# A change to a kernel

A Trainium2 kernel in raw Bass. Each change is traced through the code before it is run; then its result is given, and at the end why.

## The inputs

From the reference program:

~~~python
D_MODEL = 1024
BATCH = 1
SEQ = 512
DEPTH = 2
DEC_BATCH = 8
DEC_SEQ = 1
PAST_LEN = 256
PAGE_SIZE = 128
N_EVEN = (DEPTH + 1) // 2
N_ODD = DEPTH // 2
H_A = 4
DK_A = 64
DV_A = 2 * DK_A
Q_BLOCK = 128
H_B = 4
DK_B = 64
DV_B = 128
MLSTM_CHUNK = 128
GATE_CAP = 15.0
D_RNN = 1280
N_BLK = 5
BW = D_RNN // N_BLK
CONV_W = 4
LRU_C = 8.0
D_FF = -(-8 * D_MODEL // (3 * 256)) * 256
ALPHA = (2.0 * DEPTH) ** 0.25
BETA = (8.0 * DEPTH) ** -0.25
ALIBI_SLOPES = np.array([2.0 ** (-8.0 * (h + 1) / H_A) for h in range(H_A)], np.float32)
EVEN_SIZES = [H_A * 2 * DK_A, H_A * 2 * DK_A, H_A * DV_A, H_B * DK_B, H_B * DK_B, H_B * DV_B, H_B * DV_B, H_B, H_B]
EVEN_SPLITS = np.cumsum(EVEN_SIZES)[:-1].tolist()
P_EVEN = sum(EVEN_SIZES)
D_MIX_EVEN = H_A * DV_A + H_B * DV_B
kernel_name = "hybrid_diffattn_mlstm_rglru_decoder_step"
~~~

The reference program's inputs, by name, type and shape:

~~~text
x_prompt: float32 [1, 512, 1024]
x_sample: float32 [8, 1, 1024]
cache_k: float32 [1, 20, 128, 4, 2, 64]
cache_v: float32 [1, 20, 128, 4, 128]
state_C: float32 [1, 8, 4, 128, 64]
state_n: float32 [1, 8, 4, 64]
state_m: float32 [1, 8, 4]
state_h: float32 [1, 8, 1280]
state_conv: float32 [1, 8, 3, 1280]
page_table: int32 [8, 2]
c_prompt: float32 [1, 1024]
c_sample: float32 [8, 1024]
w_ada: float32 [2, 1024, 6144]
b_ada: float32 [2, 6144]
ln_g: float32 [2, 2, 1024]
ln_b: float32 [2, 2, 1024]
w_in_even: float32 [1, 1024, 3080]
w_out_even: float32 [1, 1024, 1024]
lam: float32 [1, 4, 64]
attn_norm_g: float32 [1, 128]
mlstm_norm_g: float32 [1, 4, 128]
b_i: float32 [1, 4]
b_f: float32 [1, 4]
w_in_odd: float32 [1, 1024, 2560]
w_out_odd: float32 [1, 1280, 1024]
conv_w: float32 [1, 4, 1280]
conv_b: float32 [1, 1280]
w_a: float32 [1, 5, 256, 256]
b_a: float32 [1, 1280]
w_x: float32 [1, 5, 256, 256]
b_x: float32 [1, 1280]
lru_lambda: float32 [1, 1280]
w_ffn_in: float32 [2, 1024, 5632]
w_ffn_out: float32 [2, 2816, 1024]
~~~

## The kernel

This version passes the check below. Parts that the changes do not touch are left out, as marked.

~~~python
from contextlib import ExitStack
import math
import numpy as np
import concourse.bass as bass
from concourse import mybir
F32 = mybir.dt.float32
F32R = mybir.dt.float32r
I32 = mybir.dt.int32
ACT = mybir.ActivationFunctionType
ALU = mybir.AluOpType
AX = mybir.AxisListType
P = 128
D = 1024
KD = D // P
# ... lines 15 to 32 left out
LAM_INIT = 0.2
BIG = 1e30
# ... lines 35 to 41 stand in the diff
def constants():
    c = np.zeros((P, C_END), np.float32)
# ... lines 44 to 55 left out
    for r in range(9):
        for j in range(4):
            c[32 * j + r, C_ADA + r] = 1.0
# ... lines 59 to 64 left out
def plan():
    st, use, order = {}, {}, []
    def one(*keys):
        for key in keys:
            use[key] = one.g
            one.g += 1
    one.g = 0
    def stage(name, n, k, m, uses):
        s = Stage(name, n, k, m, uses)
        s.c0, s.g0 = stage.c, one.g
        stage.c += n
        one.g += n * uses
        st[name] = s
# ... lines 78 to 100 stand in the diff
        if quarter == 0 and 1 <= h <= H:
            one(("mN", h - 1), ("mC", h - 1))
        if s < 16:
            if quarter == 0:
                one(("bc", h))
# ... lines 106 to 118 stand in the diff
    for t in range(8):
        one(("rb", t))
    stage("eout", 4, 8, 256, 2)
    one(("lnm", 0), ("lnq", 0))
    def ffn(l):
        for hf in range(2):
            stage(f"fi{l}{hf}", 11, 8, 256, 2)
            stage(f"fo{l}{hf}", 8, 11, 128, 1)
        one(("lnm", 2 * l + 1), ("lnq", 2 * l + 1))
    ffn(0)
    stage("oinx", 5, 8, 256, 2)
    stage("wax", 5, 4, 256, 4)
    stage("oing", 5, 8, 256, 2)
    one("osA", "osB")
    stage("oout", 8, 10, 128, 1)
    one(("lnm", 2), ("lnq", 2))
    ffn(1)
    one(*[("ty", i) for i in range(4)], "tys")
    return st, use, order
# ... lines 138 to 147 stand in the diff
        for c in range(s.c0, s.c0 + s.n):
            chunk_stage[c] = s
    n_chunks = len(chunk_stage)
    def is_ada(c):
        return chunk_stage[c].name[:3] == "ada"
    split_chunks = [c for c in range(n_chunks) if not is_ada(c)]
    split_index = {c: i for i, c in enumerate(split_chunks)}
    def chunk_last_use(c):
        s = chunk_stage[c]
        return s.g0 + (c - s.c0 + 1) * s.uses - 1
# ... lines 158 to 160 left out
    with ExitStack() as ctx:
# ... lines 162 to 165 left out
        raw = [sb(f"raw{i}", [P, SLOT]) for i in range(NRAW)]
        whi = [sb(f"whi{i}", [P, SLOT], F32R) for i in range(NSPLIT)]
        wlo = [sb(f"wlo{i}", [P, SLOT], F32R) for i in range(NSPLIT)]
        xT = sb("xT", [P, KD, 2, HT])
        cn = sb("cn", [P, C_END])
        modT = [sb(f"modT{l}", [P, 48, 9]) for l in range(2)]
        G9 = sb("G9", [P, 4, KD, 9])
        B9 = sb("B9", [P, 4, KD, 9])
        lnT = sb("lnT", [P, KD, 8])
        lnA = sb("lnA", [P, KD, 8])
        OT = sb("OT", [P, KR, 40])
        sp8 = sb("sp8", [P, 4, KR])
        bT = sb("bT", [P, 101])
# ... lines 179 to 194 left out
        cF = nc.alloc_sbuf_tensor_at("cF", [P, KD, 32], F32, offset=base)
# ... lines 196 to 210 left out
        UH, UL = at("UH", [P, KD, 2, HT], O_U, F32R), at("UL", [P, KD, 2, HT], O_U + 8 * HTB, F32R)
# ... lines 212 to 218 left out
        def am(name, shape, off, dt=F32):
            n = 4
            for x in shape[1:]:
                n *= x
            assert O_M + off + n <= O_L + 12 * HTB, name
            return at(name, shape, O_M + off, dt)
        vtok = am("vtok", [P, 4, 512], 0)
        bkv = am("bkv", [P, 4, 768], 8192)
        stok = am("stok", [P, 2048], 8192)
        rowc = am("rowc", [P, 2, SEQ], 29440)
        acol = am("acol", [P, 4, H], 33536)
        gst = sml[:, 16:24]
        ncT = am("ncT", [P, 1], 33632)
        wl = am("wl", [P, 4], 33664)
        kw = am("kw", [P, 4, DK], 33696)
        Cst = am("Cst", [P, H, DK], 53152)
        nst = am("nst", [P, H, DK], 54176)
        cmB = [am(f"cmB{i}", [P, 2, 512], 36768 + i * 4096) for i in range(2)]
        PTall = am("PT", [P, 1280], 20480)
        Ex = [am("Ex0", [P, 512], 25600), am("Ex1", [P, 512], 34720)]
        pt_off = [0, 512, 896, 1152]
        PT = [PTall[:, pt_off[i]:pt_off[i] + 512 - i * P] for i in range(4)]
        rows = am("rows", [P, 6, 2, HT], 36768)
        ktok = am("ktok", [P, 4, 512], 20480)
        Sb = [at(f"Sb{i}", [P, 2, 512], 8 * HTB + i * 4096) for i in range(2)]
# ... lines 244 to 250 stand in the diff
        stoks = am("stok_split", [P, 2, 1024], 16384, F32R)
        Vp = [at(f"Vp{i}", [P, NPG, 512], 6 * HTB + i * 4096) for i in range(4)]
        Vp += [am(f"Vp{4 + i}", [P, NPG, 512], i * 4096) for i in range(2)]
        Vp += [am(f"Vp{6 + i}", [P, NPG, 512], 16384 + i * 4096) for i in range(2)]
        qbc = am("qbc", [P, NS, 256], 24576)
        rmb = [am(f"rmb{i}", [P, 2, HT], 24576 + i * HTB) for i in range(2)]
        kbc = am("kbc", [P, NS, 256], 33280)
        Cs = am("Cs", [P, NS, 256], 41472)
        O_S = 49664
        Sc = am("Sc", [P, NPG, 64], O_S)
        Pq = am("Pq", [P, 257], O_S + 512)
        s8 = am("s8", [P, 64], O_S + 1568)
        CqS = am("CqS", [P, NS, H], O_S + 1824)
        wTs = am("wTs", [P, 3, 32], O_S + 1952)
        pks = am("pks", [P, NS, 16], O_S + 2336)
        Comb = am("Comb", [P, 32], O_S + 2848)
        sm8 = am("sm8", [P, 96], O_S + 2976)
        np8 = am("np8", [P, 512], O_S + 3360)
        t32 = am("t32", [P, 2, 32], O_S + 5408)
        cfac = am("cfac", [P, 2, 32], O_S + 5664)
        rsS = am("rsS", [P, 8, 2, HS], O_S + 5920)
# ... lines 272 to 294 left out
        raw_loaded = [sem(f"raw_loaded{i}") for i in range(NRAW)]
        hi_done, lo_done = sem("hi_done"), sem("lo_done")
        filled = sem("psum_filled")
        freed = [sem(f"psum_freed{i}") for i in range(NGRP)]
# ... lines 299 to 334 left out
        def ps(g):
            return psum[g % NGRP]
        def wait_filled(eng, g):
            eng.wait_ge(filled, g + 1)
        def free(ins, g):
            ins.then_inc(freed[g % NGRP], 1)
        def chain(eng, s):
            n = [0]
            def link(ins):
                n[0] += 1
                ins.then_inc(s, 1)
                eng.wait_ge(s, n[0])
# ... lines 347 to 356 left out
            return ps(g)[:, :, 0:HT]
# ... lines 358 to 364 stand in the diff
                return a["w_out_even"][0].rearrange("(k p) (c m) -> c p k m", p=P, m=256)
# ... lines 366 to 406 left out
        def raw_free(sp, gc, it=None):
# ... lines 408 to 411 left out
            if is_ada(old):
                t = chunk_stage[old]
                wait_filled(sp, mod_use(t, old - t.c0))
# ... lines 415 to 417 left out
        def _(sp):
            def load(s, c, it=None):
                gc = s.c0 + c
                slot = gc % NRAW
                raw_free(sp, gc, it)
                v = weight_view(s)
                if s.name[:2] == "fi":
                    src = v[bass.ds(c + it * NRAW, 1)].rearrange("a p k g m -> (a p) k g m") if it is not None else v[c]
                    dst = raw[slot][:].rearrange("p (k g m) -> p k g m", k=8, g=2)
                    for g in range(2):
                        sp.dma_start(dst[:, :, g], src[:, :, g]).then_inc(raw_loaded[slot], 16)
                else:
                    src = v[bass.ds(c + it * NRAW, 1)].rearrange("a p k m -> (a p) k m") if it is not None else v[c]
                    dst = raw[slot][:, 0:s.k * s.m].rearrange("p (k m) -> p k m", m=s.m)
                    kh = s.k // 2
                    sp.dma_start(dst[:, 0:kh], src[:, 0:kh]).then_inc(raw_loaded[slot], 16)
                    sp.dma_start(dst[:, kh:], src[:, kh:]).then_inc(raw_loaded[slot], 16)
            sp.dma_start(cn[:], a["consts"]).then_inc(consts_loaded, 16)
            for s in order:
                if s.name == "gate":
                    gc = s.c0
                    raw_free(sp, gc)
                    dst = raw[gc % NRAW][:, 0:64].rearrange("p (k g m) -> p k g m", k=8, g=2)
                    src = a["w_in_even"][0][:, E_COLS:E_COLS + 8].rearrange("(k p) (g m) -> p k g m", p=P, g=2)
                    for g in range(2):
                        sp.dma_start(dst[:, :, g], src[:, :, g]).then_inc(raw_loaded[gc % NRAW], 16)
                    continue
                if s.name == "wax":
                    for b in range(s.n):
                        gc = s.c0 + b
                        raw_free(sp, gc)
                        dst = raw[gc % NRAW][:, 0:1024].rearrange("p (g k m) -> p g k m", g=2, m=256)
                        for g, w in enumerate(("w_a", "w_x")):
                            sp.dma_start(dst[:, g], a[w][0, b].rearrange("(k p) m -> p k m", p=P)).then_inc(raw_loaded[gc % NRAW], 16)
# ... lines 452 to 457 stand in the diff
                    sp.dma_start(xtok[:], a["x_prompt"][0].rearrange("(b p) d -> p b d", p=P)).then_inc(x_loaded, 16)
                bodies = 0 if is_ada(s.c0) else (s.n - peel) // NRAW
                if bodies > 1:
                    with sp.Fori(0, bodies) as it:
                        for c in range(NRAW):
                            load(s, peel + c, it=it)
                    peel += bodies * NRAW
                for c in range(peel, s.n):
                    load(s, c)
                if s.name == "eout":
# ... lines 468 to 475 left out
        def _(pool):
# ... lines 477 to 483 left out
            pool.memset(cF[:], 0.0).then_inc(memset_done, 1)
# ... lines 485 to 587 left out
            for r in range(4):
                ln_sums(r)
                ln_center(r)
                if r == 1:
# ... lines 592 to 607 left out
                    for t in range(KR):
# ... lines 609 to 611 left out
                        else:
                            pool.wait_ge(freed[(s.g0 + t) % NGRP], (s.g0 + t) // NGRP + 1)
# ... lines 614 to 622 left out
        def middle_act(act, link, hi):
# ... lines 624 to 681 left out
            def unit_wT(u):
# ... lines 683 to 685 left out
                if u >= 2:
# ... lines 687 to 693 stand in the diff
                if s_ < 16:
# ... lines 695 to 702 left out
            hi(ada.c0 + ada.n)
            hi(ada.c0 + ada.n + 1)
# ... lines 705 to 708 left out
            nc.scalar.activation(selr[0:NS], cn[0:NS, C_SEL:C_SEL + NS * P], ACT.Identity).then_inc(tok_hi, 1)
# ... lines 710 to 758 left out
        use_gate = st["gate"].g0
        @block.scalar
        def _(act):
            link = chain(act, act_step)
            def hi(c):
                if c >= n_chunks or is_ada(c):
                    return
                s = chunk_stage[c]
                act.wait_ge(raw_loaded[c % NRAW], 32 * (c // NRAW + 1))
                w = split_index[c]
                if w >= NSPLIT:
                    wait_filled(act, chunk_last_use(split_chunks[w - NSPLIT]))
                if s.name == "gate":
                    src = raw[c % NRAW][:, 0:64].rearrange("p (k g m) -> p k g m", k=8, g=2)
                    dst = whi[w % 2][:, 0:1024].rearrange("p (k g m) -> p k g m", k=8, m=32)[:, :, 0:2, 0:4]
                    ins = nc.scalar.activation(dst, src, ACT.Identity)
                else:
                    f = chunk_floats(c)
                    ins = nc.scalar.activation(whi[w % 2][:, 0:f], raw[c % NRAW][:, 0:f], ACT.Identity)
                ins.then_inc(hi_done, 1)
                settled(act, hi_done)
# ... lines 780 to 788 left out
            g = use["tc"]
# ... lines 790 to 797 stand in the diff
                    if r >= 0 and q < 4 and t % 2:
# ... lines 799 to 801 left out
                        nc.scalar.activation(tok(ub[t % 2]), tok(nb[t % 2]), ACT.Identity, scale=G9[:, q, t, 0:1],
                                             bias=B9[:, q, t, 0:1]).then_inc(ut_ready, 1)
# ... lines 804 to 808 left out
                    if r >= 0:
                        act.wait_ge(n_ready, 8 * r + t + 1)
                        lt = lnT if r == 3 else lnA
# ... lines 812 to 825 left out
            def ffn(l):
                for hf in range(2):
                    s = st[f"fi{l}{hf}"]
                    for c in range(s.n):
                        k = (2 * l + hf) * KH + c
                        g = s.g0 + 2 * c
# ... lines 832 to 917 left out
            for t in range(KR):
# ... lines 919 to 925 left out
                if t == 5:
                    hi(s.c0 + 2)
# ... lines 928 to 935 left out
            hi(s.c0 + 3)
            for t in range(KR):
                if t >= 4 and t % 2 == 0:
                    hi(s.c0 + t // 2 + 2)
                g = s.g0 + t
# ... lines 941 to 954 left out
            for c in range(s.n):
                if c >= 1:
                    squares(2, c - 1)
                hi(s.c0 + c + 2)
            squares(2, KD - 1)
            ln_sqrt(2)
# ... lines 961 to 967 stand in the diff
            v.tensor_scalar(sml[0:4, 8:9], bgi[0:4, 0:1], 1.0 / 15.0, None, ALU.mult).then_inc(dve_q, 1)
# ... lines 969 to 982 left out
            one_row = ones[0:4, 0:1].broadcast_to([4, HALF])
# ... lines 984 to 992 left out
                                 rowc[0:4, 0].rearrange("p (a b) -> p a b", a=2), ALU.add))
# ... lines 994 to 1004 stand in the diff
            dve.wait_ge(freed[g % NGRP], g // NGRP + 1)
# ... lines 1006 to 1011 left out
            def scores(u):
# ... lines 1013 to 1017 left out
                dist = cn[:, C_DIST + 512 - n:C_DIST + 512].unsqueeze(1).broadcast_to([P, 2, n])
# ... lines 1019 to 1050 left out
            def state_keys(h):
# ... lines 1052 to 1054 left out
                v.tensor_tensor(kw[:], bkv[:, :, 512 + h * DK:512 + (h + 1) * DK],
                                wl[:].unsqueeze(2).broadcast_to([P, 4, DK]), ALU.mult).then_inc(pt_ready, 1)
                settled(dve, pt_ready)
            def head_end(h):
# ... lines 1059 to 1071 left out
                dve.wait_ge(freed[g % NGRP], g // NGRP + 1)
                v.memset(sml[:, 10:11], 0.0).then_inc(for_pe, 1)
# ... lines 1074 to 1084 stand in the diff
                    head_end(h - 1)
                if s_ >= 2:
                    outputs(s_ - 2)
                if s_ < 16:
# ... lines 1089 to 1105 stand in the diff
                free(v.tensor_copy(stok[0:NS, i * 1024:(i + 1) * 1024], ps(g)[0:NS].rearrange("p a b -> p (a b)")), g)
# ... lines 1107 to 1113 stand in the diff
                            stoks[0:NS, 0].bitcast(F32).rearrange("p (a c) -> p a c", a=2), ALU.subtract).then_inc(tok_lo, 1)
            settled(dve, tok_lo)
            for b in range(NS):
# ... lines 1117 to 1120 left out
                free(v.tensor_tensor(Kp[b % 2][:], Kp[b % 2][:], ps(g)[:, 0:1, :].broadcast_to([P, NPG, 512]), ALU.mult), g)
# ... lines 1122 to 1131 left out
            sel8 = cn[0:NS, C_SEL:C_SEL + 1024].rearrange("p (b m) -> p b m", b=8)
            link(v.tensor_tensor(s8[0:NS, 0:64].rearrange("p (b r) -> p b r", b=8), sel8[:, :, 0:8],
                                 sm8[0:NS, 40:48].unsqueeze(1).broadcast_to([NS, 8, 8]), ALU.mult))
            v.scalar_tensor_tensor(Comb[0:64], cn[0:64, C_COMB + 32:C_COMB + 64], neglam[0:64, 0:1],
                                   cn[0:64, C_COMB:C_COMB + 32], ALU.mult, ALU.add).then_inc(for_pe, 1)
# ... lines 1137 to 1140 left out
            free(v.scalar_tensor_tensor(Pq[0:64, 0:256], cn[0:64, C_DROW:C_DROW + 256], cn[0:64, C_SLOPE:C_SLOPE + 1],
# ... lines 1142 to 1249 left out
        def _(dve):
            link = chain(dve, dve_step)
            v = nc.vector
            def lo(c):
                if c >= n_chunks or is_ada(c):
                    return
                s = chunk_stage[c]
                w = split_index[c]
                dve.wait_ge(hi_done, w + 1)
                if s.name == "gate":
                    src = raw[c % NRAW][:, 0:64].rearrange("p (k g m) -> p k g m", k=8, g=2)
                    vh = whi[w % 2][:, 0:1024].rearrange("p (k g m) -> p k g m", k=8, m=32)[:, :, 0:2, 0:4]
                    vl = wlo[w % 2][:, 0:1024].rearrange("p (k g m) -> p k g m", k=8, m=32)[:, :, 0:2, 0:4]
                    ins = v.tensor_tensor(vl, src, vh.bitcast(F32), ALU.subtract)
                else:
                    f = chunk_floats(c)
                    ins = v.tensor_tensor(wlo[w % 2][:, 0:f], raw[c % NRAW][:, 0:f], whi[w % 2][:, 0:f].bitcast(F32),
                                          ALU.subtract)
                ins.then_inc(lo_done, 1)
                dve.wait_ge(lo_done, w + 1)
# ... lines 1270 to 1275 left out
            def setup_dve():
# ... lines 1277 to 1287 left out
                link(v.tensor_copy(lnT[:], rv[:, :, 8:16]))
# ... lines 1289 to 1295 left out
            def decay_and_lambda():
# ... lines 1297 to 1310 left out
                link(v.tensor_scalar(sp8[:, 3], sp8[:, 0], -8.0, None, ALU.mult))
# ... lines 1312 to 1354 stand in the diff
                    dve.wait_ge(uhi_ready, 8 * q + t + 1)
                    v.tensor_tensor(UL[:, t], ub[t % 2][:], UH[:, t].bitcast(F32), ALU.subtract).then_inc(ulo_ready, 1)
                    settled(dve, ulo_ready)
                for t in range(KD):
# ... lines 1359 to 1370 left out
                    link(v.tensor_tensor(stmp[:], smpl(n), G9[:, q, t, 1:9].rearrange("p (a b) -> p a b", a=2), ALU.mult))
                    if r < 0 or t % 2 == 0:
                        v.tensor_scalar(tok(ub[t % 2]), tok(n), G9[:, q, t, 0:1], B9[:, q, t, 0:1], ALU.mult, ALU.add)
                    v.tensor_tensor(smpl(ub[t % 2]), stmp[:], B9[:, q, t, 1:9].rearrange("p (a b) -> p a b", a=2),
# ... lines 1375 to 1378 left out
                if q < 4:
                    low(KD - 1)
                if r < 0:
                    link(v.tensor_scalar(xT[:], xT[:], ALPHA, None, ALU.mult))
            def residual(r, t, g, last):
                gt = modT[r // 2][:, (3 * (r % 2) + 2) * 8 + t]
                x = xT[:, t]
                wait_filled(dve, g)
                link(v.tensor_tensor(stmp[:], ps(g)[:, :, HALF:HT], gt[:, 1:9].rearrange("p (a b) -> p a b", a=2), ALU.mult))
                free(v.scalar_tensor_tensor(tok(x), ps(g)[:, :, 0:HALF], gt[:, 0:1], tok(x), ALU.mult, ALU.add), g)
# ... lines 1389 to 1415 left out
            def ffn(l):
                for hf in range(2):
                    s = st[f"fi{l}{hf}"]
                    for c in range(s.n):
# ... lines 1420 to 1428 left out
                        if c < s.n - 1:
                            lo(s.c0 + c + 2)
# ... lines 1431 to 1433 left out
                    lo(s.c0 + s.n + 1)
                    s = st[f"fo{l}{hf}"]
                    for c in range(s.n):
                        residual(2 * l + 1, c, s.g0 + c, hf == 1)
                        if hf == 0 or c < s.n - 1:
                            lo(s.c0 + c + 2)
# ... lines 1440 to 1443 left out
            for c in range(s.n):
                for m in range(2):
                    t, g = 2 * c + m, s.g0 + 2 * c + m
# ... lines 1447 to 1453 left out
                lo(s.c0 + c + 2)
            lo(st["gate"].c0 + 2)
            g = use["lam"]
# ... lines 1457 to 1463 stand in the diff
                    residual(0, 2 * c + m, s.g0 + 2 * c + m, True)
                if c < s.n - 1:
                    lo(s.c0 + c + 2)
# ... lines 1467 to 1470 left out
            def per_tile(col, n=NS):
                return OT[:, :, col:col + 1].broadcast_to([P, KR, n])
# ... lines 1473 to 1477 left out
            for c in range(s.n):
                for m in range(2):
                    t = 2 * c + m
                    g = s.g0 + t
# ... lines 1482 to 1492 left out
                lo(s.c0 + c + 2)
# ... lines 1494 to 1496 left out
            for b in range(st["wax"].n):
                lo(st["wax"].c0 + b + 2)
# ... lines 1499 to 1526 left out
            for t in range(KR):
                if t == 7:
                    lo(s.c0 + 6)
# ... lines 1530 to 1543 left out
            for c in range(s.n):
                residual(2, c, s.g0 + c, True)
                if c < s.n - 1:
                    lo(s.c0 + c + 2)
# ... lines 1548 to 1562 left out
            g = use["tys"]
# ... lines 1564 to 1570 stand in the diff
            begin(use["lam"])
# ... lines 1572 to 1587 stand in the diff
                for i in range(4):
                    T.transpose(ps(g)[:, 0, i * P:(i + 1) * P], blk(16 + i, tb), ident)
# ... lines 1590 to 1598 stand in the diff
            for tb in range(4):
                ins = T.transpose(ps(g)[:, 0, 4 * tb:4 * tb + 4], rows[0:4, 4, tb // 2, (tb % 2) * P:(tb % 2 + 1) * P], ident[0:4, 0:4])
            done(ins)
            g = use["gs"]
            begin(g)
            T.transpose(ps(g)[0:NS, 0, 0:4], rows[0:4, 5, 0, 0:8], ident[0:4, 0:4])
            done(T.transpose(ps(g)[0:NS, 0, 4:8], rows[0:4, 5, 0, 8:16], ident[0:4, 0:4]))
            def head_rows(h):
                g = use[("bc", h)]
                begin(g)
                sel = cn[0:4, C_SEL + h * P:C_SEL + (h + 1) * P]
                for j in range(2):
                    ins = T.matmul(ps(g)[:, j], sel, rowc[0:4, j], start=True, stop=True)
                done(ins)
            def head_scores(h, s_):
                p0 = 64 * (h % 2)
                g = use[("mS", h, s_)]
                begin(g)
# ... lines 1617 to 1621 left out
                done(ins)
            def head_sums(h):
                g = use[("mN", h)]
                begin(g)
# ... lines 1626 to 1646 left out
            def scores(u):
                h, i = u // 4, u % 4
                g = use[("S", u)]
                begin(g)
# ... lines 1651 to 1656 left out
                done(ins)
            def transposes(u):
                g = use[("T", u)]
                begin(g)
# ... lines 1661 to 1663 left out
                done(ins)
            def pv(u):
                h, i = u // 4, u % 4
                g = use[("PV", u)]
                begin(g)
                gt = use[("T", u)]
                pe.wait_ge(freed[gt % NGRP], gt // NGRP + 1)
# ... lines 1671 to 1673 left out
                done(ins)
            scores(0)
            for s_ in range(STEPS):
# ... lines 1677 to 1679 left out
                if s_ < 16:
                    if quarter == 0:
                        head_rows(h)
# ... lines 1683 to 1695 stand in the diff
                begin(g)
                for i, t in enumerate(tiles):
                    ins = T.transpose(ps(g)[0:NS, i // 4, (i % 4) * P:(i % 4 + 1) * P], smp[:, t], ident)
                done(ins)
            pe.wait_ge(for_store, 5)
            pe.wait_ge(tok_lo, 1)
            for b in range(NS):
                g = use[("qb", b)]
                begin(g)
# ... lines 1705 to 1708 left out
                done(ins)
            g = use["rms"]
            begin(g)
            for t in range(8):
                pe.wait_ge(rm_sq, t + 1)
                for hf in range(2):
                    ins = T.matmul(ps(g)[0:8, hf, 0:HALF], cn[:, C_SELV + 8 * t:C_SELV + 8 * t + 8], rsq[t % 2][:, hf, 0:HALF],
# ... lines 1716 to 1718 left out
            done(ins)
            g = use["st"]
            begin(g)
# ... lines 1722 to 1724 left out
            done(T.matmul(ps(g)[0:64, 1, 0:1], s8[0:NS, 0:64], ones[0:NS, 0:1], start=True, stop=True))
            g = use["wT"]
            begin(g)
# ... lines 1728 to 1734 left out
            for b in range(NS):
                pe.wait_ge(past_v[b], 32)
                for h in range(H):
                    for pg in range(NPG):
                        col = 4 * b + h
# ... lines 1740 to 1767 left out
        def _(pe):
            T = nc.tensor
            def begin(g, it=None, per=0):
                if g >= NGRP:
                    pe.wait_ge(freed[g % NGRP], g // NGRP if it is None else g // NGRP + it * per)
            def done(ins):
                ins.then_inc(filled, 1)
            def products(s, c, xh, xl, it=None):
                w = split_index[s.c0 + c]
                pe.wait_ge(lo_done, w + 1 if it is None else w + 1 + it * NRAW)
# ... lines 1778 to 1789 left out
            def gemm(name, xh, xl, ready, n_ready):
                s = st[name]
                slot = split_index[s.c0] % 2
# ... lines 1793 to 1795 left out
                for k in range(s.k):
                    pe.wait_ge(ready, n_ready + k + 1)
                    for m in range(s.uses):
                        g = s.g0 + m
                        wc = slice(k * s.m + m * P, k * s.m + (m + 1) * P)
                        for w, x in ((whi, xh), (whi, xl), (wlo, xh)):
                            for hf in range(2):
                                ins = T.matmul(ps(g)[:, hf, 0:HT], w[slot][:, wc], x[:, k, hf],
                                               start=(k == 0 and w is whi and x is xh), stop=(k == s.k - 1 and w is wlo))
                        if k == s.k - 1:
                            done(ins)
                bodies = (s.n - 1) // NRAW
                c0 = 1
                if bodies > 1:
                    with pe.Fori(0, bodies) as it:
                        for c in range(c0, c0 + NRAW):
                            products(s, c, xh, xl, it)
                    c0 += bodies * NRAW
# ... lines 1814 to 1822 left out
            begin(use["tc"])
            done(rows_to_cols(use["tc"], CR, 9, KD))
            begin(use["tb"])
            rows_to_cols(use["tb"], BR, 96, 1)
            done(rows_to_cols(use["tb"], NR, 5, 1, 96))
            def setup_pe():
                pe.wait_ge(x_loaded, 16)
                for tb in range(4):
                    g = use[("tx", tb)]
                    begin(g)
                    for k in range(KD):
                        ins = T.transpose(ps(g)[:].rearrange("p a (b c) -> p (a b) c", c=P)[:, k],
                                          xtok[:, tb, k * P:(k + 1) * P], ident)
                    done(ins)
                pe.wait_ge(small_loaded, 16 * N_SMALL)
                begin(use["ra"])
# ... lines 1839 to 1881 stand in the diff
                for key, acc, _, _, n in both:
                    g = use[(key, r)]
                    begin(g)
# ... lines 1885 to 1887 left out
                for key, _, last, ready, _ in both:
# ... lines 1889 to 1892 left out
                    done(ins)
# ... lines 1894 to 1902 left out
            for b in range(s.n):
# ... lines 1904 to 1906 left out
                for r in range(4):
                    g = s.g0 + 4 * b + r
                    begin(g)
                    for k in range(2):
                        w0 = (r // 2) * 512 + k * 256 + (r % 2) * P
                        wc = slice(w0, w0 + P)
                        for wt, x in ((whi, XH), (whi, XL), (wlo, XH)):
                            for hf in range(2):
                                ins = T.matmul(ps(g)[:, hf, 0:HT], wt[w % 2][:, wc], x[:, 2 * b + k, hf],
                                               start=(k == 0 and wt is whi and x is XH), stop=(k == 1 and wt is wlo))
# ... lines 1917 to 1957 left out
    arrays, ins = {}, {}
# ... lines 1959 to 1961 left out
        ins[name] = nc.dram_tensor(f"in_{name}", arr.shape, mybir.dt.from_np(arr.dtype), kind="ExternalInput").ap()
# ... lines 1963 to 1966 left out
~~~

## The check

Each version is built for the chip and then run in the instruction-level simulator with its race detector on. The run must end, and the outputs must be finite and agree with the reference within bounds. A version can fail by a data race, a semaphore race, a deadlock, NaN or inf, wrong values, a read of memory that it has not written, or a refusal by the build. The simulator fills memory that was never written with NaN and refuses most reads of bytes that still belong to an earlier tile.

## Change 1, to the kernel above

~~~diff
--- before.py
+++ after.py
@@ -35,7 +35,7 @@
 EPS = 1e-5
 NRAW, NSPLIT, NGRP = 4, 2, 4
 SLOT = 2048
-STEPS, ADA_EARLY = 18, 6
+STEPS, NA, NB, NB_EARLY = 18, 8, 20, 4
 C_ID, C_MASK, C_DIST, C_SEL, C_COMB, C_SLOPE, C_DROW, C_ADA = 0, 128, 640, 1152, 2176, 2240, 2241, 2498
 C_SELV = 2507
 C_END = 2571
@@ -78,23 +78,18 @@
         order.append(s)
     stage.c = 0
     one("tc", "tb")
-    stage("ada0", 24, 8, 256, 2)
+    stage("ada0", NA, 8, 256, 2)
     one(*[("tx", i) for i in range(4)], "ra", "to")
     stage("ein", 12, 8, 256, 2)
     stage("gate", 1, 8, 128, 1)
     one("lam")
-    stage("ada1", 24, 8, 256, 0)
-    def mod(c):
-        one(("mod", c))
-        if c >= 1:
-            one(("sel", c - 1))
+    stage("adaB", 2 * NB, 8, 256, 0)
     for i in range(4):
-        one(("kv", i))
-        mod(i)
+        one(("kv", i), ("mod", i))
+        if i >= 1:
+            one(("sel", i - 1))
     for i in range(4):
         one(("bkv", i))
-        if i < ADA_EARLY - 4:
-            mod(4 + i)
     one("acol", "gs", ("S", 0))
     for s in range(STEPS):
         h, quarter = s // 4, s % 4
@@ -106,13 +101,15 @@
             one(("mS", h, quarter))
         if s >= 2:
             one(("PV", s - 2))
-        one(("mod", ADA_EARLY + s))
+        if NB_EARLY + s < NB:
+            one(("mod", NB_EARLY + s))
         if s < 15:
             one(("S", s + 1))
         if 1 <= s < 17:
             one(("T", s - 1))
-        one(("sel", ADA_EARLY + s - 1))
-    one(("sel", 23), "stokA", "stokB")
+        if NB_EARLY + s <= NB:
+            one(("sel", NB_EARLY + s - 1))
+    one("stokA", "stokB")
     for b in range(NS):
         one(("qb", b))
     one("rms", "st", "wT", "pvs", "pk", "rmsS")
@@ -138,10 +135,8 @@
 def trunk(nc, a, o):
     st, use, order = plan()
     def mod_use(s, c):
-        return use[("mod", c)] if s.name == "ada1" else s.g0 + (2 * c - 1 if c else 0)
+        return use[("mod", c // 2)] if s.name == "adaB" else s.g0 + (2 * c - 1 if c else 0)
     def sel_use(s, c):
-        if s.name == "ada1":
-            return use[("sel", c)]
         return s.g0 + (2 * c + 2 if c < s.n - 1 else 2 * c + 1)
     chunk_stage = {}
     for s in order:
@@ -244,7 +239,7 @@
         Wb = [am(f"Wb{i}", [P, 512], 44960 + i * 2048) for i in range(2)]
         wTb = [am(f"wTb{i}", [P, 512], 49056 + i * 2048) for i in range(2)]
         st8 = [am(f"st8{i}", [P, 8], 55200 + i * 32) for i in range(2)]
-        modrow = am("modrow", [P, 2, 256], 56192)
+        modrow = am("modrow", [P, 512], 56192)
         rsq = [at(f"rsq{i}", [P, 2, HT], (4 + i) * HTB) for i in range(2)]
         selr = at("selr", [P, NS * P], 6 * HTB + 4 * 4096, F32R)
         Kp = [am(f"Kp{i}", [P, NPG, 512], i * 4096) for i in range(2)]
@@ -358,7 +353,9 @@
         def weight_view(s):
             n = s.name
             if n[:3] == "ada":
-                return a["w_ada"][int(n[3])].rearrange("(k p) (c m) -> c p k m", p=P, m=256)
+                both = [a["w_ada"][l].rearrange("(k p) (c m) -> c p k m", p=P, m=256) for l in range(2)]
+                first = 0 if n == "ada0" else NA
+                return [both[c // 24][c % 24] for c in range(first, first + s.n)]
             if n == "ein":
                 return a["w_in_even"][0][:, 0:E_COLS].rearrange("(k p) (c m) -> c p k m", p=P, m=256)
             if n == "eout":
@@ -452,6 +449,8 @@
                     continue
                 turn = s.c0 > 0 and is_ada(s.c0 - 1) != is_ada(s.c0)
                 peel = min(s.n, NRAW) if s.c0 == 0 or turn else 0
+                if is_ada(s.c0) and s.c0 > 0:
+                    peel = s.n
                 for c in range(peel):
                     load(s, c)
                 if s.c0 == 0:
@@ -687,7 +686,7 @@
                     wait_filled(act, use[("PV", u - 2)])
                 free(nc.scalar.activation(wTb[u % 2][:, 0:n], ps(g)[:, 0, 0:n], ACT.Identity), g)
                 act.wait_ge(freed[g % NGRP], g // NGRP + 1)
-            ada = st["ada1"]
+            ada = st["adaB"]
             act.wait_ge(for_store, 1)
             for s_ in range(STEPS):
                 h, quarter = s_ // 4, s_ % 4
@@ -790,8 +789,8 @@
             wait_filled(act, g)
             free(nc.scalar.activation(cF[:, :, 0:9], ps(g)[:, 0, 0:72].rearrange("p (k c) -> p k c", c=9), ACT.Identity), g)
             act.wait_ge(freed[g % NGRP], g // NGRP + 1)
-            hi(24)
-            hi(25)
+            hi(NA)
+            hi(NA + 1)
             def split_u(q):
                 r = q - 1
                 for t in range(KD):
@@ -961,7 +960,7 @@
             split_u(3)
             ffn(1)
             split_u(4)
-        def middle_dve(dve, link, lo, modulation_rows, select, modulation_sums):
+        def middle_dve(dve, link, lo, pair_rows, pair_select, scale_and_shift, gate_plus_one):
             v = nc.vector
             v.tensor_copy(smp[:, 0:20].rearrange("p t (a b) -> p t a b", a=2), proj[:, 0:20, :, HALF:HT]).then_inc(for_pe, 1)
             settled(dve, for_pe)
@@ -994,11 +993,10 @@
             link(v.tensor_copy(rows[0:4, 5, 0, 0:8].rearrange("p (a b) -> p a b", a=2), smpl(rows[0:4, 0])))
             v.tensor_copy(rows[0:4, 5, 0, 8:16].rearrange("p (a b) -> p a b", a=2), smpl(x_f)).then_inc(for_pe, 1)
             settled(dve, for_pe)
-            ada = st["ada1"]
-            for c in range(ADA_EARLY):
-                modulation_rows(ada, c)
-                if c >= 1:
-                    select(ada, c - 1)
+            for d in range(NB_EARLY):
+                if d >= 1:
+                    pair_select(d - 1)
+                pair_rows(d)
             g = use["acol"]
             wait_filled(dve, g)
             free(v.tensor_copy(acol[:], ps(g)[:, 0, 0:16].rearrange("p (a b) -> p a b", a=4)), g)
@@ -1074,11 +1072,9 @@
                 settled(dve, for_pe)
             for s_ in range(STEPS):
                 h, quarter = s_ // 4, s_ % 4
-                c = ADA_EARLY + s_
+                d = NB_EARLY + s_
                 if s_ < 16:
                     scores(s_)
-                if s_ >= 1:
-                    select(ada, c - 2)
                 if 1 <= s_ < 17:
                     weights(s_ - 1)
                 if quarter == 0 and 1 <= h <= H:
@@ -1089,17 +1085,18 @@
                     decayed(s_)
                     if quarter == 3:
                         state_keys(h)
-                modulation_rows(ada, c)
-            lo(ada.c0 + ada.n)
-            lo(ada.c0 + ada.n + 1)
+                if d <= NB:
+                    pair_select(d - 1)
+                if d < NB:
+                    pair_rows(d)
+            lo(st["eout"].c0)
+            lo(st["eout"].c0 + 1)
             v.memset(sml[:, 10:11], 0.0).then_inc(for_store, 1)
             settled(dve, for_store)
             v.memset(sml[:, 10:11], 0.0).then_inc(region_q, 1)
             settled(dve, region_q)
             v.memset(sml[:, 10:11], 0.0).then_inc(for_store, 1)
             settled(dve, for_store)
-            select(ada, 22)
-            select(ada, 23)
             for i, key in enumerate(("stokA", "stokB")):
                 g = use[key]
                 wait_filled(dve, g)
@@ -1107,7 +1104,12 @@
                 dve.wait_ge(freed[g % NGRP], g // NGRP + 1)
                 v.memset(sml[:, 10:11], 0.0).then_inc(for_store, 1)
                 settled(dve, for_store)
-            modulation_sums(1)
+            gate_plus_one(0, 0)
+            scale_and_shift(1)
+            gate_plus_one(0, 1)
+            for j in range(2):
+                scale_and_shift(2 + j)
+                gate_plus_one(1, j)
             dve.wait_ge(tok_hi, 2)
             v.tensor_tensor(stoks[0:NS, 1].rearrange("p (a c) -> p a c", a=2),
                             stok[0:NS].rearrange("p (a c) -> p a c", c=512)[:, 0:4:3],
@@ -1312,43 +1314,58 @@
                 link(v.tensor_tensor(lamr[0:1, 260:261], lamr[0:1, 259:260], lamr[0:1, 258:259], ALU.subtract))
                 v.tensor_scalar(neglr[0:1], lamr[0:1, 260:261], -LAM_INIT, None, ALU.add).then_inc(for_pe, 1)
                 settled(dve, for_pe)
-            def select(s, c):
+            def select(c):
+                s = st["ada0"]
                 g = sel_use(s, c)
-                l = int(s.name[3])
                 wait_filled(dve, g)
-                b = bT[:, l * 48 + 2 * c:l * 48 + 2 * c + 2].unsqueeze(2).broadcast_to([P, 2, 9])
-                free(v.tensor_tensor(modT[l][:, 2 * c:2 * c + 2], ps(g)[:, 0, 0:18].rearrange("p (r c) -> p r c", c=9),
+                b = bT[:, 2 * c:2 * c + 2].unsqueeze(2).broadcast_to([P, 2, 9])
+                free(v.tensor_tensor(modT[0][:, 2 * c:2 * c + 2], ps(g)[:, 0, 0:18].rearrange("p (r c) -> p r c", c=9),
                                      b, ALU.add), g)
                 dve.wait_ge(freed[g % NGRP], g // NGRP + 1)
-            def modulation_rows(s, c):
-                g = mod_use(s, c)
+            def modulation_rows(c):
+                g = mod_use(st["ada0"], c)
                 wait_filled(dve, g)
-                free(v.tensor_copy(modrow[:, c % 2], ps(g)[:, 0, 0:256]), g)
-                dve.wait_ge(freed[g % NGRP], g // NGRP + 1)
-            def modulation_sums(l):
-                for j in range(2):
-                    q = 2 * l + j
-                    r = q - 1
-                    sc, sh, gt = (modT[l][:, (3 * j + i) * 8:(3 * j + i + 1) * 8] for i in (1, 0, 2))
-                    link(v.tensor_scalar(G9[:, q], sc, 1.0, None, ALU.add))
-                    link(v.tensor_scalar(gt, gt, 1.0, None, ALU.add))
-                    if r < 0:
-                        link(v.tensor_copy(B9[:, q], sh))
-                    else:
-                        lb = lnT[:, :, 4 + r:5 + r].broadcast_to([P, KD, 9])
-                        lg = lnT[:, :, r:r + 1].broadcast_to([P, KD, 9])
-                        link(v.tensor_tensor(B9[:, q], G9[:, q], lb, ALU.mult))
-                        link(v.tensor_tensor(B9[:, q], B9[:, q], sh, ALU.add))
-                        link(v.tensor_tensor(G9[:, q], G9[:, q], lg, ALU.mult))
-            for c in range(24):
-                modulation_rows(st["ada0"], c)
+                free(v.tensor_copy(modrow[:, (c % 2) * 256:(c % 2 + 1) * 256], ps(g)[:, 0, 0:256]), g)
+                dve.wait_ge(freed[g % NGRP], g // NGRP + 1)
+            def pair_rows(d):
+                g = use[("mod", d)]
+                wait_filled(dve, g)
+                free(v.tensor_copy(modrow[:], ps(g)[:, 0]), g)
+                dve.wait_ge(freed[g % NGRP], g // NGRP + 1)
+            def pair_select(d):
+                g = use[("sel", d)]
+                l, c = (NA + 2 * d) // 24, (NA + 2 * d) % 24
+                wait_filled(dve, g)
+                b = bT[:, l * 48 + 2 * c:l * 48 + 2 * c + 4].unsqueeze(2).broadcast_to([P, 4, 9])
+                free(v.tensor_tensor(modT[l][:, 2 * c:2 * c + 4], ps(g)[:, 0, 0:36].rearrange("p (r c) -> p r c", c=9),
+                                     b, ALU.add), g)
+                dve.wait_ge(freed[g % NGRP], g // NGRP + 1)
+            def part(q, i):
+                l, j = q // 2, q % 2
+                return modT[l][:, (3 * j + i) * 8:(3 * j + i + 1) * 8]
+            def gate_plus_one(l, j):
+                gt = part(2 * l + j, 2)
+                link(v.tensor_scalar(gt, gt, 1.0, None, ALU.add))
+            def scale_and_shift(q):
+                r = q - 1
+                link(v.tensor_scalar(G9[:, q], part(q, 1), 1.0, None, ALU.add))
+                if r < 0:
+                    link(v.tensor_copy(B9[:, q], part(q, 0)))
+                else:
+                    lb = lnT[:, :, 4 + r:5 + r].broadcast_to([P, KD, 9])
+                    lg = lnT[:, :, r:r + 1].broadcast_to([P, KD, 9])
+                    link(v.tensor_tensor(B9[:, q], G9[:, q], lb, ALU.mult))
+                    link(v.tensor_tensor(B9[:, q], B9[:, q], part(q, 0), ALU.add))
+                    link(v.tensor_tensor(G9[:, q], G9[:, q], lg, ALU.mult))
+            for c in range(NA):
+                modulation_rows(c)
                 if c >= 1:
-                    select(st["ada0"], c - 1)
-            select(st["ada0"], 23)
-            lo(24)
-            lo(25)
+                    select(c - 1)
+            select(NA - 1)
+            lo(NA)
+            lo(NA + 1)
             setup_dve()
-            modulation_sums(0)
+            scale_and_shift(0)
             def make_u(q):
                 r = q - 1
                 def low(t):
@@ -1457,7 +1474,7 @@
             wait_filled(dve, g)
             free(v.tensor_copy(neglam[:], ps(g)[:, 0, 0:1]), g)
             dve.wait_ge(freed[g % NGRP], g // NGRP + 1)
-            middle_dve(dve, link, lo, modulation_rows, select, modulation_sums)
+            middle_dve(dve, link, lo, pair_rows, pair_select, scale_and_shift, gate_plus_one)
             s = st["eout"]
             for c in range(s.n):
                 for m in range(2):
@@ -1564,7 +1581,7 @@
             wait_filled(dve, g)
             v.tensor_copy(ysamp[0:NS], ps(g)[0:NS].rearrange("p a b -> p (a b)")).then_inc(out_ready, 1)
             settled(dve, out_ready)
-        def middle_pe(pe, begin, done, mod_products, mod_select):
+        def middle_pe(pe, begin, done, pair_products, pair_select):
             T = nc.tensor
             def blk(t, tb, lo_=0, hi_=P):
                 return proj[lo_:hi_, t, tb // 2, (tb % 2) * P:(tb % 2 + 1) * P]
@@ -1572,16 +1589,15 @@
             pe.wait_ge(for_pe, 1)
             done(T.matmul(ps(use["lam"])[:, 0, 0:1], ones[0:1, :], neglr[0:1], start=True, stop=True))
             pe.wait_ge(evac, 24)
-            ada = st["ada1"]
             for tb in range(4):
                 g = use[("kv", tb)]
                 begin(g)
                 for i in range(8):
                     ins = T.transpose(ps(g)[:, i // 4, (i % 4) * P:(i % 4 + 1) * P], blk(4 + i, tb), ident)
                 done(ins)
-                mod_products(ada, tb)
+                pair_products(tb)
                 if tb >= 1:
-                    mod_select(ada, tb - 1)
+                    pair_select(tb - 1)
             for tb in range(4):
                 g = use[("bkv", tb)]
                 begin(g)
@@ -1590,9 +1606,6 @@
                 for i in range(2):
                     ins = T.transpose(ps(g)[:, 1, i * P:(i + 1) * P], blk(14 + i, tb), ident)
                 done(ins)
-                if tb < ADA_EARLY - 4:
-                    mod_products(ada, 4 + tb)
-                    mod_select(ada, 3 + tb)
             pe.wait_ge(for_pe, 3)
             g = use["acol"]
             begin(g)
@@ -1683,13 +1696,14 @@
                     head_scores(h, quarter)
                 if s_ >= 2:
                     pv(s_ - 2)
-                mod_products(ada, ADA_EARLY + s_)
+                if NB_EARLY + s_ < NB:
+                    pair_products(NB_EARLY + s_)
                 if s_ < 15:
                     scores(s_ + 1)
                 if 1 <= s_ < 17:
                     transposes(s_ - 1)
-                mod_select(ada, ADA_EARLY + s_ - 1)
-            mod_select(ada, 23)
+                if NB_EARLY + s_ <= NB:
+                    pair_select(NB_EARLY + s_ - 1)
             pe.wait_ge(for_store, 3)
             for key, tiles in (("stokA", list(range(8))), ("stokB", [8, 9, 10, 11, 12, 13, 14, 15])):
                 g = use[key]
@@ -1839,43 +1853,55 @@
                 done(rows_to_cols(use["ra"], RA, 16, KD))
                 begin(use["to"])
                 done(rows_to_cols(use["to"], RO, 40, KR))
-            def mod_products(s, c, it=None):
-                gc = s.c0 + c
-                slot = gc % NRAW
-                landed_ = 32 * (gc // NRAW + 1)
-                pe.wait_ge(raw_loaded[slot], landed_ if it is None else landed_ + it * 32)
-                g = mod_use(s, c)
-                begin(g, it, 2)
+            def packed(g, slot, col):
                 for k in range(KD):
                     j = 32 * (k % 4)
-                    ins = T.matmul(ps(g)[j:j + 32, 0, 0:256], cF[:, k], raw[slot][:, k * 256:(k + 1) * 256],
+                    ins = T.matmul(ps(g)[j:j + 32, 0, col:col + 256], cF[:, k], raw[slot][:, k * 256:(k + 1) * 256],
                                    start=(k < 4), stop=(k >= 4))
+                return ins
+            def mod_products(c):
+                pe.wait_ge(raw_loaded[c % NRAW], 32 * (c // NRAW + 1))
+                g = mod_use(st["ada0"], c)
+                begin(g)
+                done(packed(g, c % NRAW, 0))
+            def mod_select(c):
+                g = sel_use(st["ada0"], c)
+                begin(g)
+                gm = mod_use(st["ada0"], c)
+                pe.wait_ge(freed[gm % NGRP], gm // NGRP + 1)
+                for k in range(2):
+                    col = (c % 2) * 256 + k * P
+                    ins = T.matmul(ps(g)[:, 0, k * 9:(k + 1) * 9], modrow[:, col:col + P], cn[:, C_ADA:C_ADA + 9],
+                                   start=True, stop=True)
                 done(ins)
-            def mod_select(s, c, it=None):
-                g = sel_use(s, c)
-                begin(g, it, 2)
-                gm = mod_use(s, c)
-                pe.wait_ge(freed[gm % NGRP], gm // NGRP + 1 if it is None else gm // NGRP + 1 + it * 2)
-                for k in range(2):
-                    ins = T.matmul(ps(g)[:, 0, k * 9:(k + 1) * 9], modrow[:, c % 2, k * P:(k + 1) * P],
-                                   cn[:, C_ADA:C_ADA + 9], start=True, stop=True)
+            def pair_products(d):
+                g = use[("mod", d)]
+                begin(g)
+                for e in range(2):
+                    gc = st["adaB"].c0 + 2 * d + e
+                    pe.wait_ge(raw_loaded[gc % NRAW], 32 * (gc // NRAW + 1))
+                    ins = packed(g, gc % NRAW, 256 * e)
+                done(ins)
+            def pair_select(d):
+                g = use[("sel", d)]
+                begin(g)
+                gm = use[("mod", d)]
+                pe.wait_ge(freed[gm % NGRP], gm // NGRP + 1)
+                for k in range(4):
+                    ins = T.matmul(ps(g)[:, 0, k * 9:(k + 1) * 9], modrow[:, k * P:(k + 1) * P], cn[:, C_ADA:C_ADA + 9],
+                                   start=True, stop=True)
                 done(ins)
             g = use["tc"]
             pe.wait_ge(freed[g % NGRP], g // NGRP + 1)
-            s = st["ada0"]
-            for c in range(NRAW):
-                mod_products(s, c)
+            for c in range(NA):
+                mod_products(c)
                 if c >= 1:
-                    mod_select(s, c - 1)
-            with pe.Fori(0, s.n // NRAW - 1) as it:
-                for c in range(NRAW, 2 * NRAW):
-                    mod_products(s, c, it)
-                    mod_select(s, c - 1, it)
-            mod_select(s, s.n - 1)
+                    mod_select(c - 1)
+            mod_select(NA - 1)
             setup_pe()
             gemm("ein", UH, UL, ulo_ready, 0)
             products(st["gate"], 0, UH, UL)
-            middle_pe(pe, begin, done, mod_products, mod_select)
+            middle_pe(pe, begin, done, pair_products, pair_select)
             gemm("eout", MH, ML, mix_lo, 0)
             def ln_sums(r):
                 both = (("lnm", accS, xT[:, KD - 1], z_ready, 13), ("lnq", accQ, sqb[(KD - 1) % 2], sq_ready, 14))
~~~

### Trace

**Step 1, the hunks.**
- Constants: `ADA_EARLY` goes; `NA, NB, NB_EARLY = 8, 20, 4` come.
- `plan()`: `ada0` shrinks to 8 chunks. `adaB` has 40 chunks and 20 pairs of uses `("mod", d)`, `("sel", d)`. The step order of PSUM uses changes at both ends.
- `mod_use`, `sel_use`: index by pair.
- `modrow`: `[P, 2, 256]` becomes `[P, 512]`.
- `weight_view`: returns a list of chunk views over both layers.
- SP: `peel = s.n` for the later ada stage.
- ACT: `hi(NA)`, `hi(NA + 1)`, `st["adaB"]`.
- DVE middle: `pair_select(d-1)` before `pair_rows(d)`; sums split into `scale_and_shift` and `gate_plus_one`.
- PE: `packed`, `pair_products`, `pair_select`; the `Fori` over `ada0` goes.

**Step 2, do chunk numbers and slots still meet?** Before: ada0 0–23, ein 24–35, gate 36, ada1 37–60, eout 61. Now: ada0 0–7, ein 8–19, gate 20, adaB 21–60, eout 61. Chunk 8 and chunk 24 both give raw slot 0, and `split_index` of ein's first chunk is still 0. `hi(NA)` and `lo(NA)` name chunk 8. `ada.c0 + ada.n` is 61, which equals `st["eout"].c0`. The split order is unchanged: w = 13 is chunk 61. ACT and DVE name the same chunks.

**Step 3, PSUM phases.** ada0 falls from 48 uses to 16, a difference of 32. The middle falls from 48 to 40, a difference of 8. Both are multiples of `NGRP` = 4, so each later use keeps its slot, and the `Fori` arithmetic of ein and the ffn stages sees the same phase. Inside ada0, g0 = 2: mod0 2, mod1 3, sel0 4, mod7 15, sel6 16, sel7 17. `sel_use` gives 2+14 = 16 for c = 6 and 2+15 = 17 for c = 7, in PE's issue order.

**Step 4, the weights.** `first` is 8 for adaB and the range is 8..47. Entry 0 is layer 0 chunk 8, entry 16 is layer 1 chunk 0, entry 39 is layer 1 chunk 23. The list is only indexed as `v[c]`: `bodies = 0 if is_ada(s.c0)` leaves `it` as None, so `bass.ds` never meets it. ada0 peels 4 and loads 4..7 in the tail loop.

**Step 5, can SP and PE block each other over raw slots?** Chunk 2d+1 of adaB overwrites chunk 2d-3, and `raw_free` waits `wait_filled(sp, mod_use(...))`, which is pair d-2. PE's pair d waits both its chunks at `32 * (gc // NRAW + 1)`. Pair 0 uses 21 and 22 (slots 1, 2; value 192); pair 19 uses 59 and 60 (slots 3, 0; values 480, 512). Pair d never needs pair d itself to be filled for its loads. Each next increment on a slot follows PE's wait through `filled`. The first four replace chunks 17–20; that branch of `raw_free` is left out and not altered.

**Step 6, does the second half of a pair spoil the first in PSUM?** Both halves write bank 0 of the group. For e = 0, k = 0..3 start quadrants 0..3 and k = 4..7 add. For e = 1, `start=(k < 4)` clears `has_written` over the whole bank × quadrant, columns 0..255 included. The Trainium skill's PSUM page says such a start clears bits and keeps data, and harms only a group that is still to accumulate. The e = 0 groups ended at k = 7 before e = 1 began, and matmuls complete in order. Columns 256..511 then start and accumulate on their own bits. A `[32, 256]` output at partition 0/32/64/96 stays within one bank. The four starts in `pair_select` each write once and never accumulate, so they are sound too.

**Step 7, modrow is now a single buffer. Can pair d overwrite it before PE has read pair d-1?** DVE calls `pair_select(d - 1)` first, with `wait_filled(dve, use[("sel", d-1)])`, an increment on PE's last reading matmul. `pair_rows(d)` follows. In the early loop d = 1: sel0, rows1. At step 0: sel3, rows4. At step 15: sel18, rows19. At step 16: sel19 only. In the other direction, PE's `pair_select` waits `freed` of mod d, set when the copy completes. During ada0 the halves alternate, as the same rows/select order requires. The size is still 2048 bytes at 56192.

**Step 8, early deadlock check.** Relative uses: kv0 0, mod0 1, kv1 2, mod1 3, sel0 4, kv2 5, mod2 6, sel1 7, kv3 8, mod3 9, sel2 10, bkv0..3 11–14, acol 15, gs 16, S0 17. sel1 needs mod1 freed: rows1, which needs sel0 filled, which PE has already issued. sel2 needs mod2 freed: rows2 after sel1. bkv2 needs mod3 freed: rows3 after sel2. sel0 needs kv0 freed; that line is left out, but the old order had the same need. No cycle appears.

**Step 9, the steps: DVE now waits for sel(d-1) inside the same step. Is PE able to reach it?** Step 0: bc0 18, mS0 19, mod4 20, S1 21, sel3 22. S1 needs S0 freed by `scores(0)`; sel3 needs bc0. Both precede DVE's wait or belong to undisturbed code. Step 1: mS1, mod5, S2, T0, sel4. S2 needs S1 freed (`scores(1)`), T0 needs sel3 freed (step 0), sel4 needs mS1 freed (`decayed(1)`, earlier in the DVE step). Steady step: S(s+1) needs sel(d-2), T(s-1) needs mS(s), sel(d-1) needs PV(s-2). DVE has done select, `decayed(s)` and `outputs(s-2)` by then, and `weights(s-1)` as well.

Step 4: mN0 needs mod7 (rows7 at the end of step 3), mC0 needs S4, bc1 T2, mS4 sel6, PV2 mN0, mod8 mC0, S5 bc1, T3 mS4, sel7 PV2. Step 15: mod19, T14, sel18, where sel18 needs mS15. Step 16: mN3 needs PV13, mC3 needs mod19, T15 needs sel18, sel19 needs mN3. DVE's `head_end(3)` precedes its wait for sel19. stokA and stokB need PV14 and T15. PE, plan and DVE agree on the conditions `< NB` and `<= NB`.

**Step 10, values and first writers.** ada0 fills `modT[0][:, 0:16]`, exactly `part(0, 0)` and `part(0, 1)`, all that `scale_and_shift(0)` reads. d = 0 writes columns 16:20 of layer 0, d = 7 columns 44:48, d = 8 columns 0:4 of layer 1, d = 19 columns 44:48. The bias slice ends at 96. The 36 PSUM columns are four 9-column blocks from modrow columns 0, 128, 256, 384, in the order of the two chunks.

**Step 11, late scale and shift.** `G9[:, 1]` is now written in the middle. Its readers are `make_u(1)` on DVE and `split_u(1)` on ACT, which scales `nb` for odd t. That data follows `residual(0, ...)`, which DVE issues after the linked sums, so the chain orders it as it does q = 2, 3. Gates 16:24 and 40:48 of layer 0 get their +1 before `residual(0)` and `residual(1)`. All four q and four gates are covered once; `lnT` is written in `setup_dve`, before use. `residual` is the only printed reader of gates.

**Step 12, weighing.** No fault was followed to a failure. The riskiest new access is `v.tensor_copy(modrow[:], ps(g)[:, 0])` into the single buffer; it is closed by `wait_filled(dve, g)` in the preceding `pair_select(d - 1)`. What stays open lies in left-out lines that might name a removed stage or rely on an old order. The forecast is a pass.

Verdict before the run: it passes the check (chance of passing: 88 in 100).

### Result

The version passed the check. It also gave the right result on a Trainium2 chip.

## Why change 1 passed

A near version failed with a data race:

~~~text
RaceCondition: Single-core race (core 0)
WRITE(modrow_101) without proper synchronization with prior op READ(modrow_101) which is PE instruction #1390, but this WRITE is only synchronized with PE instructions through #1389.
Prior Instruction I-8284 :  PE Matmult wait:S[psum_freed3]>=13 out=[dt.float32@ps2_set:[[1024, 128], [1, 9]]] in=[dt.float32@cn_set+2498:[[2571, 128], [1, 9]], dt.float32@modrow_101_set:[[512, 128], [1, 128]]] start_tensor_calc=True stop_tensor_calc=True tile_size=(128, 128) tile_position=(0, 0) 
[cut]
~~~

From that version to this one:

~~~diff
--- before.py
+++ after.py
@@ -995,7 +995,7 @@
             settled(dve, for_pe)
             for d in range(NB_EARLY):
-                pair_rows(d)
                 if d >= 1:
                     pair_select(d - 1)
+                pair_rows(d)
             g = use["acol"]
             wait_filled(dve, g)
@@ -1076,6 +1076,4 @@
                 if s_ < 16:
                     scores(s_)
-                if 1 <= s_ and d - 2 < NB:
-                    pair_select(d - 2)
                 if 1 <= s_ < 17:
                     weights(s_ - 1)
@@ -1088,4 +1086,6 @@
                     if quarter == 3:
                         state_keys(h)
+                if d <= NB:
+                    pair_select(d - 1)
                 if d < NB:
                     pair_rows(d)
~~~

`modrow` is now one `[P, 512]` buffer, filled whole for every pair, so the copy of pair d must wait until PE has read pair d-1. `pair_rows(d)` waits only for the products of pair d, and PE issues those before `pair_select(d - 1)`. The protection is DVE's order: `pair_select(d - 1)` comes first, and its `wait_filled(dve, g)` is met by the increment on PE's last matmul reading `modrow`.

The near version put `pair_rows(d)` before `pair_select(d - 1)` in the early loop, and in the steps selected only d-2 before filling d. Its message fits d = 1. With the middle starting at use 50, mod 0 is use 51, so sel 0 waits psum_freed3 for 51 // 4 + 1 = 13, the wait printed on the matmul that reads `modrow`. The WRITE is likely `pair_rows(1)`, ordered only through #1389, while the reader is #1390. The rule comes from code and message: a semaphore wait orders only the work up to its increment. The old kernel ran rows before select safely through its two halves, `modrow[:, c % 2]`, as `ada0` still does with `(c % 2) * 256`.

The trace in hindsight. The forecast was right. Step 7 decided it: it asked about exactly this overwrite and closed it with the wait in `pair_select(d - 1)`, for the early loop and for steps 0, 15 and 16. One line of step 1 is false: it says that `mod_use` and `sel_use` index by pair, but only `mod_use` does, with `c // 2` for `adaB`; `sel_use` just loses its `ada1` branch and still counts single chunks of `ada0`, as step 3 uses it. The slip does not touch the verdict. The chunk numbers, the semaphore values 192, 480 and 512, the use offsets 0 to 17, the use drops of 32 and 8, and step 9's slot predecessors all recount correctly. Step 5 rested partly on the left-out branch of `raw_free`, and step 8 on the left-out release of kv0. The pass settles both for this program in the simulator, as well as step 12's doubt about left-out lines naming a removed stage; the chip run gave the right result as well.

To carry over. When a double buffer becomes a single one that each round fills whole, check that the writer waits for the previous round's last read before it writes, in the early loop as well as the main one; a wait for the new round's products does not cover reads issued after them.
